# A change to a kernel

A Trainium2 kernel in Tile. Each change is traced through the code before it is run; then its result is given, and at the end why.

## The inputs

From the reference program:

~~~python
D_MODEL = 1024
BATCH = 1
SEQ = 2048
DEPTH = 1
N_MIXERS = 4
EXPAND = 2
EXP_WIDTH = EXPAND * D_MODEL
CHUNK = 128
GM_HEADS = 8
GM_HEAD_DIM = EXP_WIDTH // GM_HEADS
CONV_WIDTH = 31
SHORT_CONV_WIDTH = 3
POOL_WINDOWS = (2, 4, 8, 16)
POOL_GROUP = EXP_WIDTH // len(POOL_WINDOWS)
EPS = 1e-6
N_GM = (DEPTH + 3) // N_MIXERS
N_CV = (DEPTH + 2) // N_MIXERS
N_SC = (DEPTH + 1) // N_MIXERS
N_PL = DEPTH // N_MIXERS
kernel_name = "hybrid_interleaved_conv_pool_gmlp_encoder"
_first_inputs = setup_inputs
_narrow_inputs = setup_inputs
~~~

The reference program's inputs, by name, type and shape:

~~~text
x: float32 [1, 2048, 1024]
c: float32 [1, 1024]
norm_g: float32 [1, 1024]
ada_w: float32 [1, 1024, 3072]
ada_b: float32 [1, 3072]
gm_w_in: float32 [1, 1024, 6144]
gm_ln_g: float32 [1, 2048]
gm_ln_b: float32 [1, 2048]
gm_sp_w: float32 [1, 8, 128, 128]
gm_sp_b: float32 [1, 8, 128]
gm_w_out: float32 [1, 2048, 1024]
cv_w_in: float32 [0, 1024, 6144]
cv_dw_w: float32 [0, 31, 2048]
cv_dw_b: float32 [0, 2048]
cv_ln_g: float32 [0, 2048]
cv_ln_b: float32 [0, 2048]
cv_w_out: float32 [0, 2048, 1024]
sc_w_in: float32 [0, 1024, 8192]
sc_conv_w: float32 [0, 3, 2048]
sc_w_out: float32 [0, 2048, 1024]
pl_w_in: float32 [0, 1024, 4096]
pl_w: float32 [0, 4, 512, 512]
pl_b: float32 [0, 4, 512]
pl_scale: float32 [0, 2048]
pl_w_out: float32 [0, 2048, 1024]
final_g: float32 [1024]
~~~

## The kernel

This version passes the check below. Lines that stand in the diff are not repeated here, as marked.

~~~python
from contextlib import ExitStack
import concourse.bass as bass
import concourse.tile as tile
from concourse import mybir
from concourse.masks import make_identity
from concourse._compat import with_exitstack
F32 = mybir.dt.float32
F32R = mybir.dt.float32r
BF16 = mybir.dt.bfloat16
AF = mybir.ActivationFunctionType
ALU = mybir.AluOpType
PSUM = bass.MemoryType.PSUM
DRAM = bass.MemoryType.DRAM
P = 128
EPS = 1e-6
@with_exitstack
def kernel_body(
    ctx: ExitStack,
    tc: tile.TileContext,
    x: bass.AP,
    c: bass.AP,
    norm_g: bass.AP,
    ada_w: bass.AP,
    ada_b: bass.AP,
    w_in: bass.AP,
    ln_g: bass.AP,
    ln_b: bass.AP,
    sp_w: bass.AP,
    sp_b: bass.AP,
    w_out: bass.AP,
    final_g: bass.AP,
    out: bass.AP,
):
    nc = tc.nc
    T, D = x.shape
    E = w_out.shape[0]
    H = sp_w.shape[0]
    NB = 2
    TB = T // NB
    HT = TB // 2
    NCH = TB // P
    KD = D // P
    KH = KD // 2
    KE = E // P
    FU = E // H
    FB = 512
    NDB = D // FB
    const = ctx.enter_context(tc.tile_pool(name="const", bufs=1))
    spool = ctx.enter_context(tc.tile_pool(name="spool", bufs=1))
# ... lines 50 to 55 stand in the diff
    dram = ctx.enter_context(tc.tile_pool(name="dram", bufs=1, space=DRAM))
    def acc_bank(name):
        return acc.tile([P, 512], F32, tag="acc", name=name)
    def aux_bank(name):
        return aux.tile([P, 512], F32, tag="aux", name=name)
    v_dram = [dram.tile([P, NCH, FU], F32, name=f"v_dram{j}") for j in range(H)]
    g_dram = [[dram.tile([P, TB], F32, name=f"g_dram{b}_{e}") for e in range(KE)] for b in range(NB)]
    h_dram = [dram.tile([P, TB], F32, name=f"h_dram{k}") for k in range(KD)]
    gate_dram = dram.tile([1, D], F32, name="gate_dram")
    addt_dram = dram.tile([P, KE, P], F32, name="addt_dram")
    ident = const.tile([P, P], F32, name="ident")
    make_identity(nc, ident)
    ones = const.tile([P, P], F32, name="ones")
    nc.vector.memset(ones, 1.0)
    mhalf = const.tile([P, NCH], F32, name="mhalf")
    nc.vector.memset(mhalf, -0.5)
    mscale = const.tile([P, KD], F32, name="mscale")
    mshift = const.tile([P, KD], F32, name="mshift")
    c_act = const.tile([P, KD], F32, name="c_act")
    lncols = const.tile([P, 2 * KE], F32, name="lncols")
    R_LG, R_LB = 0, KE
    spT = const.tile([P, H, P], F32, name="spT")
    wq = {
        "v": w_in[:, E:2 * E].rearrange("(k p) f -> p k f", p=P),
        "u": w_in[:, 0:E].rearrange("(k p) f -> p k f", p=P),
        "z": w_in[:, 2 * E:3 * E].rearrange("(k p) f -> p k f", p=P),
    }
    ada_v = ada_w.rearrange("(k p) n -> p k n", p=P)
    def rstd_of(ss, n, name):
        r = small.tile([P, n], F32, tag="rstd", name=name)
        m = small.tile([P, n], F32, tag="rstd_in", name=name + "_m")
# ... lines 87 to 94 stand in the diff
        nc.vector.tensor_scalar(xt, xt, r, None, op0=ALU.mult)
    def split(hi, lo, src):
        nc.scalar.activation(hi, src, AF.Copy)
        nc.vector.tensor_tensor(lo, src, hi.bitcast(F32), op=ALU.subtract)
    def split_w(src, name, shape=(P, KH, P)):
        hi = whp.tile(list(shape), F32R, tag="hi", name=f"hi_{name}")
        lo = wlp.tile(list(shape), F32R, tag="lo", name=f"lo_{name}")
        split(hi, lo, src)
        return hi, lo
    def mm3(ps, sh, sl, mh, ml, first, last):
# ... lines 105 to 141 stand in the diff
                nc.vector.tensor_scalar(a, aw[:, :, k, :], c_act[:, k:k + 1], None, op0=ALU.mult)
            else:
                nc.vector.scalar_tensor_tensor(
                    a, aw[:, :, k, :], c_act[:, k:k + 1], a, op0=ALU.mult, op1=ALU.add
                )
        pm = aux_bank(f"pm_{j}")
        for s in range(2):
            for i in range(2):
                nc.tensor.matmul(
                    pm[:, s:s + 1], lhsT=am[:, i, s, :], rhs=ones[:, 0:1],
# ... lines 152 to 232 stand in the diff
            nc.vector.tensor_tensor(self.b11, self.b22, self.b11, op=ALU.subtract)
            self.ps5 = self.prod(S1, w, "p5")
        def p6(self):
            n = self.name
            w = split_w(self.b11, f"t2_{n}")
# ... lines 238 to 244 stand in the diff
            w = split_w(self.b22, f"b22_{self.name}")
            ps = self.prod(S4, w, "p3")
            self.c12 = self.tile("c12")
            self.add(ps, self.u4, self.c12)
            self.finish(self.c12)
        def p7(self):
            w = split_w(self.b12, f"t3_{self.name}")
            ps = self.prod(S3, w, "p7")
            self.add(ps, self.u4)
            self.finish(self.u4)
            self.add(ps, self.u2)
        def p4(self):
            w = split_w(self.b11, f"t4_{self.name}")
# ... lines 258 to 284 stand in the diff
        for ch in range(NCH):
            nc.vector.tensor_scalar(
# ... lines 287 to 293 stand in the diff
        for m in range(2):
            for f in range(2):
                cb = 2 * u.j + f
                pm = aux_bank(f"pmix_{u.name}_{m}_{f}")
                for i in range(NCH // 2):
                    nc.tensor.matmul(
                        pm[:, i * P:(i + 1) * P],
# ... lines 301 to 330 stand in the diff
        )
        ps = aux_bank(f"ps_sp_{g}")
        for i in range(4):
            nc.tensor.transpose(ps[:, i * P:(i + 1) * P], sp_sb[:, i, :], ident)
        nc.vector.tensor_copy(
            spT[:, 4 * g:4 * g + 4, :], ps.rearrange("p (h q) -> p h q", q=P)
        )
        ps = aux_bank(f"ps_rs_{g}")
        nc.tensor.matmul(ps, lhsT=ones, rhs=spT[:, 4 * g:4 * g + 4, :], start=True, stop=True)
        at = vp.tile([P, 4, 2, P], F32, tag="v", name=f"addt_{g}")
        for i in range(4):
            for f in range(2):
                cb = (4 * g + i) * 2 + f
                nc.vector.scalar_tensor_tensor(
                    at[:, i, f, :], ps[:, i * P:(i + 1) * P],
                    lncols[:, R_LB + cb:R_LB + cb + 1], spb[:, i, :],
                    op0=ALU.mult, op1=ALU.add,
                )
        nc.sync.dma_start(
            addt_dram[:, 8 * g:8 * g + 8, :], at.rearrange("p h f q -> p (h f) q")
        )
    def prepare_gate():
        gm = vp.tile([P, D], F32, tag="v", name="gm")
        for k2 in range(KD // 2):
            gw = wraw.tile([P, 2, D], F32, tag="raw", name=f"gw_{k2}")
            nc.sync.dma_start(gw, ada_v[:, 2 * k2:2 * k2 + 2, 2 * D:3 * D])
            for i in range(2):
                k = 2 * k2 + i
                if k == 0:
                    nc.vector.tensor_scalar(gm, gw[:, 0, :], c_act[:, 0:1], None, op0=ALU.mult)
                else:
                    nc.vector.scalar_tensor_tensor(
                        gm, gw[:, i, :], c_act[:, k:k + 1], gm, op0=ALU.mult, op1=ALU.add
                    )
        grow = vp.tile([P, D], F32, tag="v", name="grow")
        nc.sync.dma_start(grow[0:1, :], ada_b[:, 2 * D:3 * D])
        for b in range(NDB):
            ps = aux_bank(f"ps_gate_{b}")
            sl = slice(b * FB, (b + 1) * FB)
            nc.tensor.matmul(ps, lhsT=ones, rhs=gm[:, sl], start=True, stop=True)
            nc.vector.tensor_tensor(grow[0:1, sl], ps[0:1, :], grow[0:1, sl], op=ALU.add)
        nc.sync.dma_start(gate_dram, grow[0:1, :])
    def prepare_h(tp):
        xt = vp.tile([P, 2, D], F32, tag="v", name=f"x_1_{tp}")
# ... lines 375 to 384 stand in the diff
                    nc.tensor.transpose(
                        ps[:, (2 * kk + i) * P:(2 * kk + i + 1) * P],
                        xt[:, i, k * P:(k + 1) * P], ident,
# ... lines 388 to 450 stand in the diff
            fg = op.tile([P, D], F32, name=f"fg_{b}")
            nc.sync.dma_start(fg, final_g.rearrange("(o d) -> o d", o=1).broadcast_to([P, D]))
            for q in range(2):
                po = {}
                for ch in range(HT // P):
                    for db in range(NDB):
                        n = f"po_{b}_{q}_{ch}_{db}"
                        po[ch, db] = acc_bank(n) if len(po) < 6 else aux_bank(n)
                for e in range(KE):
# ... lines 460 to 469 stand in the diff
                        for db in range(NDB)
                    ]
                    for ch in range(HT // P):
                        cs = slice(ch * P, (ch + 1) * P)
                        for db in range(NDB):
# ... lines 475 to 494 stand in the diff
                    nc.vector.scalar_tensor_tensor(y, y, r, fg, op0=ALU.mult, op1=ALU.mult)
                    nc.sync.dma_start(out[t0:t0 + P, :], y)
_INS = [
    "x", "c", "norm_g", "ada_w", "ada_b", "gm_w_in", "gm_ln_g", "gm_ln_b",
    "gm_sp_w", "gm_sp_b", "gm_w_out", "final_g",
]
def kernel(**inputs):
    import numpy as _np
    import concourse.bacc as _bacc
    import concourse.tile as _tile
    from concourse import mybir as _mybir
    from concourse.bass_utils import run_bass_kernel_spmd as _run
    nc = _bacc.Bacc("TRN2", target_bir_lowering=False, num_devices=1)
    arrays, args = {}, []
    for name in _INS:
        a = _np.asarray(inputs[name])
        if name in ("x", "ada_w", "gm_w_in", "gm_sp_w", "gm_sp_b", "gm_w_out"):
            a = a.reshape(a.shape[1:])
        a = _np.ascontiguousarray(a)
        arrays[f"in_{name}_dram"] = a
        args.append(
            nc.dram_tensor(
                f"in_{name}_dram", a.shape, _mybir.dt.from_np(a.dtype), kind="ExternalInput"
            ).ap()
        )
    shape = arrays["in_x_dram"].shape
    args.append(
        nc.dram_tensor("out_dram", shape, _mybir.dt.float32, kind="ExternalOutput").ap()
    )
    with _tile.TileContext(nc) as tc:
        kernel_body(tc, *args)
    r = _run(nc, [arrays], core_ids=[0])
    return r.results[0]["out_dram"].reshape((1, *shape))
~~~

## The check

Each version is built for the chip and then run in the instruction-level simulator with its race detector on. The run must end, and the outputs must be finite and agree with the reference within bounds. A version can fail by a data race, a semaphore race, a deadlock, NaN or inf, wrong values, a read of memory that it has not written, or a refusal by the build. The simulator fills memory that was never written with NaN and refuses most reads of bytes that still belong to an earlier tile. Tile gives a tile its slot at its first write; tiles of one tag take their slots in the order in which the code first writes them, while other ready work may be reordered; a deadlock over slots is found when the kernel is built.

## Change 1, to the kernel above

~~~diff
--- before.py
+++ after.py
@@ -50,6 +50,7 @@
     wraw = ctx.enter_context(tc.tile_pool(name="wraw", bufs=2))
     whp = ctx.enter_context(tc.tile_pool(name="whp", bufs=4))
     wlp = ctx.enter_context(tc.tile_pool(name="wlp", bufs=4))
+    cp = ctx.enter_context(tc.tile_pool(name="cp", bufs=15))
     small = ctx.enter_context(tc.tile_pool(name="small", bufs=2))
     acc = ctx.enter_context(tc.tile_pool(name="acc", bufs=6, space=PSUM))
     aux = ctx.enter_context(tc.tile_pool(name="aux", bufs=2, space=PSUM))
@@ -87,8 +88,8 @@
         nc.vector.tensor_scalar(m, ss, 1.0 / D, EPS, op0=ALU.mult, op1=ALU.add)
         nc.gpsimd.tensor_tensor(r, m, mhalf[:, :n], op=ALU.pow)
         return r
-    def normalize_x(pool, xt, name):
-        sq = pool.tile([P, D], BF16, tag="sq", name=f"sq_{name}", bufs=1)
+    def normalize_x(xt, name):
+        sq = c_tile(f"sq_{name}", (P, D), BF16)
         ss = small.tile([P, 1], F32, tag="ss", name=f"ss_{name}")
         nc.scalar.activation(sq, xt, AF.Square, accum_out=ss)
         r = rstd_of(ss, 1, f"r_{name}")
@@ -105,37 +106,32 @@
         nc.tensor.matmul(ps, lhsT=sh, rhs=mh, start=first, stop=False)
         nc.tensor.matmul(ps, lhsT=sh, rhs=ml, start=False, stop=False)
         nc.tensor.matmul(ps, lhsT=sl, rhs=mh, start=False, stop=last)
+    def c_tile(name, shape=(P, HT), dt=F32):
+        return cp.tile(list(shape), dt, tag="c", name=name)
     A11, A12, A22, S1, S2, S3, S4 = range(7)
-    def build_s(pool, b, k, lo_half, hi_half):
-        a11, a21 = lo_half[:, 0:HT], lo_half[:, HT:TB]
-        a12, a22 = hi_half[:, 0:HT], hi_half[:, HT:TB]
-        res = {}
-        def put(i, src):
-            hi = spool.tile([P, HT], F32R, tag=f"sh{i}_{k}", name=f"sh_{b}_{i}_{k}")
-            lo = spool.tile([P, HT], F32R, tag=f"sl{i}_{k}", name=f"sl_{b}_{i}_{k}")
-            split(hi, lo, src)
-            res[i] = (hi, lo)
-        def comb(i, p, q, op):
-            t = pool.tile([P, HT], F32, tag="st", name=f"st_{b}_{i}_{k}", bufs=3)
-            nc.vector.tensor_tensor(t, p, q, op=op)
-            put(i, t)
-            return t
-        put(A11, a11)
-        s1 = comb(S1, a21, a22, ALU.add)
-        s2 = comb(S2, s1, a11, ALU.subtract)
-        comb(S4, a12, s2, ALU.subtract)
-        put(A12, a12)
-        comb(S3, a11, a21, ALU.subtract)
-        put(A22, a22)
-        return res
+    S = [[None] * KH for _ in range(7)]
+    def s_slot(i, k, part, dt, name, shape=(P, HT)):
+        return spool.tile(list(shape), dt, tag=f"s{part}{i}_{k}", name=name)
+    def put(b, i, k, src):
+        hi = s_slot(i, k, "h", F32R, f"sh_{b}_{i}_{k}")
+        lo = s_slot(i, k, "l", F32R, f"sl_{b}_{i}_{k}")
+        split(hi, lo, src)
+        S[i][k] = (hi, lo)
+    def comb(b, i, k, p, q, op, t=None):
+        if t is None:
+            t = c_tile(f"st_{b}_{i}_{k}")
+        nc.vector.tensor_tensor(t, p, q, op=op)
+        put(b, i, k, t)
+        return t
     R_C, R_G, R_SH, R_SC, NR = 0, KD, 2 * KD, 3 * KD, 4 * KD
+    NF = 6
     def mod_load(j):
         aw = wraw.tile([P, 2, KD, P], F32, tag="raw", name=f"aw_{j}")
         for s in range(2):
             nc.sync.dma_start(aw[:, s], ada_v[:, :, s * D + j * P:s * D + (j + 1) * P])
         return aw
-    def mod_block(pool, cols, j, aw):
-        am = pool.tile([P, 2, 2, P], F32, tag="am", name=f"am_{j}", bufs=2)
+    def mod_block(cols, j, aw):
+        am = s_slot(A22, j % KH, "hl"[j // KH], F32, f"am_{j}", (P, 2, 2, P))
         for k in range(KD):
             a = am[:, k % 2]
             if k < 2:
@@ -152,81 +148,82 @@
                     start=i == 0, stop=i == 1,
                 )
         nc.vector.tensor_tensor(
-            mshift[:, j:j + 1], pm[:, 0:1], cols[:, R_SH + j:R_SH + j + 1], op=ALU.add
-        )
-        nc.vector.tensor_tensor(
             mscale[:, j:j + 1], pm[:, 1:2], cols[:, R_SC + j:R_SC + j + 1], op=ALU.add
         )
         nc.vector.tensor_scalar(
             mscale[:, j:j + 1], mscale[:, j:j + 1], 1.0, cols[:, R_G + j:R_G + j + 1],
             op0=ALU.add, op1=ALU.mult,
         )
-    S = [None] * KH
-    with tc.tile_pool(name="start", bufs=1) as st:
-        rows = st.tile([P, P], F32, tag="rows", name="rows")
-        nc.sync.dma_start(rows[R_C:R_C + KD, :], c.rearrange("o (k p) -> (o k) p", p=P))
-        nc.sync.dma_start(rows[R_G:R_G + KD, :], norm_g.rearrange("o (k p) -> (o k) p", p=P))
-        nc.sync.dma_start(
-            rows[R_SH:R_SH + 2 * KD, :], ada_b[:, 0:2 * D].rearrange("o (k p) -> (o k) p", p=P)
-        )
-        cols = st.tile([P, NR], F32, name="cols")
-        ps_r = aux_bank("ps_rows")
-        nc.tensor.transpose(ps_r[:, :NR], rows[:NR, :], ident[:NR, :NR])
-        nc.scalar.activation(c_act, ps_r[:, R_C:R_C + KD], AF.Silu)
-        nc.vector.tensor_copy(cols, ps_r[:, :NR])
-        aw0 = mod_load(0)
-        xnT = st.tile([P, KD, TB], F32, name="xnT")
-        for ch in range(NCH):
-            xt = st.tile([P, D], F32, tag="x", name=f"x_0_{ch}", bufs=2)
-            nc.sync.dma_start(xt, x[ch * P:(ch + 1) * P, :])
-            normalize_x(st, xt, f"0_{ch}")
-            for g in range(KD // 4):
-                ps = acc_bank(f"psx_{ch}_{g}")
-                for i in range(4):
-                    k = 4 * g + i
-                    nc.tensor.transpose(ps[:, i * P:(i + 1) * P], xt[:, k * P:(k + 1) * P], ident)
-                nc.scalar.activation(
-                    xnT[:, 4 * g:4 * g + 4, ch * P:(ch + 1) * P],
-                    ps.rearrange("p (i t) -> p i t", t=P), AF.Copy,
-                )
-        for k in range(KH):
-            for kk in (k, k + KH):
-                mod_block(st, cols, kk, aw0 if kk == 0 else mod_load(kk))
-                nc.vector.tensor_scalar(
-                    xnT[:, kk], xnT[:, kk], mscale[:, kk:kk + 1], mshift[:, kk:kk + 1],
-                    op0=ALU.mult, op1=ALU.add,
-                )
-            S[k] = build_s(st, 0, k, xnT[:, k], xnT[:, k + KH])
+        nc.vector.tensor_tensor(
+            mshift[:, j:j + 1], pm[:, 0:1], cols[:, R_SH + j:R_SH + j + 1], op=ALU.add
+        )
+    def modulate(out, src, k):
+        nc.scalar.activation(
+            out, src, AF.Identity, bias=mshift[:, k:k + 1], scale=mscale[:, k:k + 1]
+        )
+    def load_half(pool, m):
+        tiles = []
+        for ch in range(HT // P):
+            xt = pool.tile([P, D], F32, tag="x", name=f"x_{m}_{ch}", bufs=4)
+            t0 = m * HT + ch * P
+            nc.sync.dma_start(xt, x[t0:t0 + P, :])
+            tiles.append(xt)
+        return tiles
+    def transpose_half(tiles, m, k, bank):
+        ps = bank(f"psx_{m}_{k}")
+        for ch, xt in enumerate(tiles):
+            nc.tensor.transpose(ps[:, ch * P:(ch + 1) * P], xt[:, k * P:(k + 1) * P], ident)
+        return ps
+    def first_load(k):
+        src = w_in[k * P:(k + 1) * P, E:E + NF * FU].rearrange("p (j f) -> p j f", f=FU)
+        pieces = []
+        for i, (j0, j1) in enumerate(((0, 4), (4, NF))):
+            raw = s_slot(S1 if k < KH else S2, k % KH, "hl"[i], F32, f"wf_{k}_{i}", (P, j1 - j0, P))
+            nc.sync.dma_start(raw, src[:, j0:j1, 0:P])
+            pieces.append(raw)
+        return pieces
+    def first_split(k, pieces):
+        ws = []
+        for i, raw in enumerate(pieces):
+            n = raw.shape[1]
+            hi = whp.tile([P, n, P], F32R, tag="hi", name=f"hi_wf_{k}_{i}")
+            lo = wlp.tile([P, n, P], F32R, tag="lo", name=f"lo_wf_{k}_{i}")
+            nc.scalar.activation(hi, raw, AF.Copy)
+            nc.gpsimd.tensor_tensor(lo, raw, hi.bitcast(F32), op=ALU.subtract)
+            ws += [(hi[:, j, :], lo[:, j, :]) for j in range(n)]
+        return ws
     class Unit:
         def __init__(self, b, kind, j):
             self.b, self.kind, self.j = b, kind, j
             self.name = f"{b}_{kind}_{j}"
+            self.c1 = self.c11 = self.u2 = self.raw = None
             self.func = AF.Silu if kind == "z" else AF.Gelu_apprx_tanh
         def load(self):
             raw = wraw.tile([P, KD, FU], F32, tag="raw", name=f"raw_{self.name}")
             nc.sync.dma_start(raw, wq[self.kind][:, :, self.j * FU:(self.j + 1) * FU])
+            self.raw = raw
             self.b11, self.b12 = raw[:, 0:KH, 0:P], raw[:, 0:KH, P:FU]
             self.b21, self.b22 = raw[:, KH:KD, 0:P], raw[:, KH:KD, P:FU]
         def prod(self, i, w, name):
             hi, lo = w
             ps = acc_bank(f"{name}_{self.name}")
             for k in range(KH):
-                mm3(ps, hi[:, k, :], lo[:, k, :], *S[k][i], k == 0, k == KH - 1)
+                mm3(ps, hi[:, k, :], lo[:, k, :], *S[i][k], k == 0, k == KH - 1)
             return ps
         def tile(self, name):
-            return cp.tile([P, HT], F32, tag="c", name=f"{name}_{self.name}")
+            return c_tile(f"{name}_{self.name}")
         def finish(self, t):
             nc.scalar.activation(t, t, self.func)
         def add(self, ps, t, out=None):
             nc.vector.tensor_tensor(t if out is None else out, ps, t, op=ALU.add)
-        def p1(self):
-            n = self.name
-            self.load()
-            w = split_w(self.b11, f"b11_{n}")
-            nc.vector.tensor_tensor(self.b11, self.b12, self.b11, op=ALU.subtract)
-            ps = self.prod(A11, w, "p1")
+        def p1(self, ps=None):
+            if ps is None:
+                w = split_w(self.b11, f"b11_{self.name}")
+                ps = self.prod(A11, w, "p1")
             self.c1 = self.tile("c1")
             nc.scalar.activation(self.c1, ps, AF.Copy)
+        def t1(self):
+            nc.vector.tensor_tensor(self.b11, self.b12, self.b11, op=ALU.subtract)
         def p5(self):
             n = self.name
             w = split_w(self.b11, f"t1_{n}")
@@ -238,7 +235,11 @@
             nc.vector.tensor_tensor(self.b11, self.b21, self.b11, op=ALU.subtract)
             nc.vector.tensor_tensor(self.b12, self.b22, self.b12, op=ALU.subtract)
             ps = self.prod(S2, w, "p6")
-            self.u2, self.u4 = self.tile("u2"), self.tile("u4")
+            if self.c11 is None:
+                self.u2 = self.tile("u2")
+            else:
+                self.u2 = self.c1
+            self.u4 = self.tile("u4")
             self.add(ps, self.c1, self.u2)
             self.add(self.ps5, self.u2, self.u4)
         def p3(self):
@@ -258,27 +259,28 @@
             ps = self.prod(A22, w, "p4")
             self.add(ps, self.u2)
             self.finish(self.u2)
-        def p2(self):
-            w = split_w(self.b21, f"b21_{self.name}")
-            ps = self.prod(A12, w, "p2")
-            self.add(ps, self.c1)
-            self.finish(self.c1)
-            self.c = [[self.c1, self.c12], [self.u2, self.u4]]
-    def after_v(u, stats):
-        for cp2 in range(NCH // 2):
-            cm = u.c[cp2 // 2]
-            ps = aux_bank(f"psv_{u.name}_{cp2}")
-            for i in range(2):
-                c0 = ((cp2 % 2) * 2 + i) * P
-                for f in range(2):
-                    nc.tensor.transpose(
-                        ps[:, (2 * i + f) * P:(2 * i + f + 1) * P], cm[f][:, c0:c0 + P], ident
-                    )
-            vt = two.tile([P, 2, FU], F32, tag="two", name=f"vt_{u.name}_{cp2}")
-            nc.scalar.activation(vt, ps.rearrange("p (i f) -> p i f", f=FU), AF.Copy)
-            for i in range(2):
-                nc.vector.bn_stats(stats[:, 2 * cp2 + i, u.j, :], vt[:, i, :])
-            nc.sync.dma_start(v_dram[u.j][:, 2 * cp2:2 * cp2 + 2, :], vt)
+        def p2(self, ps=None):
+            if ps is None:
+                w = split_w(self.b21, f"b21_{self.name}")
+                ps = self.prod(A12, w, "p2")
+            self.c11 = self.tile("c11") if self.u2 is None else self.c1
+            self.add(ps, self.c1, self.c11)
+            self.finish(self.c11)
+        def parts(self):
+            return {(0, 0): self.c11, (0, 1): self.c12, (1, 0): self.u2, (1, 1): self.u4}
+    def after_v(u, m, f, ct, stats):
+        n = f"{u.name}_{m}_{f}"
+        ps = aux_bank(f"psv_{n}")
+        for i in range(HT // P):
+            nc.tensor.transpose(ps[:, i * P:(i + 1) * P], ct[:, i * P:(i + 1) * P], ident)
+        vt = c_tile(f"vt_{n}", (P, HT // P, P))
+        nc.scalar.activation(vt, ps.rearrange("p (i f) -> p i f", f=P), AF.Copy)
+        c0 = m * (HT // P)
+        for i in range(HT // P):
+            nc.vector.bn_stats(stats[:, c0 + i, 2 * u.j + f, :], vt[:, i, :])
+        nc.sync.dma_start(
+            v_dram[u.j][:, c0:c0 + HT // P, f * P:(f + 1) * P], vt
+        )
     def load_v(b, j, mv, lr):
         vt = vp.tile([P, NCH, FU], F32, tag="v", name=f"vn_{b}_{j}")
         nc.sync.dma_start(vt, v_dram[j])
@@ -287,7 +289,7 @@
                 vt[:, ch, :], vt[:, ch, :], mv[:, ch, 0:1], lr[:, ch:ch + 1],
                 op0=ALU.subtract, op1=ALU.mult,
             )
-        at = two.tile([P, 2, P], F32, tag="at", name=f"at_{b}_{j}", bufs=2)
+        at = vp.tile([P, 2, P], F32, tag="at", name=f"at_{b}_{j}")
         nc.sync.dma_start(at, addt_dram[:, 2 * j:2 * j + 2, :])
         return vt, at
     def after_u(u, vt, at):
@@ -301,30 +303,30 @@
                         lhsT=vt[:, m * (NCH // 2) + i, f * P:(f + 1) * P], rhs=spT[:, u.j, :],
                         start=True, stop=True,
                     )
-                t = two.tile([P, NCH // 2, P], F32, tag="two", name=f"t_{u.name}_{m}_{f}")
+                t = c_tile(f"t_{u.name}_{m}_{f}", (P, NCH // 2, P))
                 nc.vector.scalar_tensor_tensor(
                     t, pm.rearrange("p (n t) -> p n t", t=P), lncols[:, R_LG + cb:R_LG + cb + 1],
                     at[:, f:f + 1, :].broadcast_to([P, NCH // 2, P]), op0=ALU.mult, op1=ALU.add,
                 )
-                ct = u.c[m][f]
+                ct = u.parts()[m, f]
                 nc.vector.tensor_tensor(ct, ct, t.rearrange("p n t -> p (n t)"), op=ALU.mult)
     def after_z(u, uu):
         for f in range(2):
             for m in range(2):
-                ct = u.c[m][f]
-                nc.vector.tensor_tensor(ct, uu.c[m][f], ct, op=ALU.mult)
+                ct = u.parts()[m, f]
+                nc.vector.tensor_tensor(ct, uu.parts()[m, f], ct, op=ALU.mult)
                 nc.sync.dma_start(g_dram[u.b][2 * u.j + f][:, m * HT:(m + 1) * HT], ct)
     def prepare_ln():
-        lrows = two.tile([P, P], F32, tag="two", name="lrows")
+        lrows = c_tile("lrows", (P, P))
         nc.sync.dma_start(lrows[0:KE, :], ln_g.rearrange("o (k p) -> (o k) p", p=P))
         nc.sync.dma_start(lrows[KE:2 * KE, :], ln_b.rearrange("o (k p) -> (o k) p", p=P))
         ps = aux_bank("ps_lrows")
         nc.tensor.transpose(ps[:, :2 * KE], lrows[:2 * KE, :], ident[:2 * KE, :2 * KE])
         nc.vector.tensor_copy(lncols, ps[:, :2 * KE])
     def prepare_spatial(g):
-        sp_sb = two.tile([P, 4, P], F32, tag="two", name=f"sp_sb_{g}")
+        sp_sb = c_tile(f"sp_sb_{g}", (P, 4, P))
         nc.sync.dma_start(sp_sb, sp_w[4 * g:4 * g + 4].rearrange("h p q -> p h q"))
-        spb = two.tile([P, 4, P], F32, tag="two", name=f"spb_{g}")
+        spb = c_tile(f"spb_{g}", (P, 4, P))
         nc.sync.dma_start(
             spb,
             sp_b[4 * g:4 * g + 4].rearrange("(o h) p -> o h p", o=1).broadcast_to([P, 4, P]),
@@ -375,10 +377,10 @@
         t0 = TB + tp * 2 * P
         nc.sync.dma_start(xt, x[t0:t0 + 2 * P, :].rearrange("(i p) d -> p i d", p=P))
         for i in range(2):
-            normalize_x(two, xt[:, i, :], f"1_{tp}_{i}")
+            normalize_x(xt[:, i, :], f"1_{tp}_{i}")
         for k2 in range(KD // 2):
             ps = aux_bank(f"psh_{tp}_{k2}")
-            ht = two.tile([P, 2, 2 * P], F32, tag="two", name=f"ht_{tp}_{k2}")
+            ht = c_tile(f"ht_{tp}_{k2}", (P, 2, 2 * P))
             for kk in range(2):
                 k = 2 * k2 + kk
                 for i in range(2):
@@ -388,63 +390,151 @@
                     )
             for kk in range(2):
                 k = 2 * k2 + kk
-                nc.scalar.activation(
-                    ht[:, kk, :], ps[:, 2 * kk * P:2 * (kk + 1) * P], AF.Identity,
-                    bias=mshift[:, k:k + 1], scale=mscale[:, k:k + 1],
+                modulate(ht[:, kk, :], ps[:, 2 * kk * P:2 * (kk + 1) * P], k)
+                nc.sync.dma_start(h_dram[k][:, tp * 2 * P:(tp + 1) * 2 * P], ht[:, kk, :])
+    stats = const.tile([P, NCH, KE, 6], F32, name="stats")
+    mv = const.tile([P, NCH, 2], F32, name="mv")
+    lm = const.tile([P, NCH], F32, name="lm")
+    lr = const.tile([P, NCH], F32, name="lr")
+    def layer_norm():
+        for ch in range(NCH):
+            nc.vector.bn_aggr(mv[:, ch, :], stats[:, ch])
+        nc.vector.tensor_scalar(lm, mv[:, :, 1], EPS, None, op0=ALU.add)
+        nc.gpsimd.tensor_tensor(lr, lm, mhalf, op=ALU.pow)
+    for b in range(NB):
+        order = range(H) if b else [*range(NF, H), *range(NF)]
+        units = [Unit(b, "v", j) for j in order]
+        for j in range(H):
+            units += [Unit(b, "u", j), Unit(b, "z", j)]
+        done = set()
+        def after_c11(u):
+            after_v(u, 0, 0, u.c11, stats)
+            done.add((u.j, 0, 0))
+        if b == 0:
+            with tc.tile_pool(name="start", bufs=1) as st:
+                rows = st.tile([P, P], F32, name="rows")
+                nc.sync.dma_start(rows[R_C:R_C + KD, :], c.rearrange("o (k p) -> (o k) p", p=P))
+                nc.sync.dma_start(
+                    rows[R_G:R_G + KD, :], norm_g.rearrange("o (k p) -> (o k) p", p=P)
                 )
-                nc.sync.dma_start(h_dram[k][:, tp * 2 * P:(tp + 1) * 2 * P], ht[:, kk, :])
-    for b in range(NB):
-        with tc.tile_pool(name=f"cp{b}", bufs=14) as cp, \
-                tc.tile_pool(name=f"vp{b}", bufs=2) as vp, \
-                tc.tile_pool(name=f"two{b}", bufs=3) as two:
-            stats = small.tile([P, NCH, H, 6], F32, tag="stats", name=f"stats_{b}", bufs=1)
-            mv = small.tile([P, NCH, 2], F32, tag="mv", name=f"mv_{b}", bufs=1)
-            lm = small.tile([P, NCH], F32, tag="lm", name=f"lm_{b}", bufs=1)
-            lr = small.tile([P, NCH], F32, tag="lr", name=f"lr_{b}", bufs=1)
-            heads = {}
-            def layer_norm():
-                for ch in range(NCH):
-                    nc.vector.bn_aggr(mv[:, ch, :], stats[:, ch])
-                nc.vector.tensor_scalar(lm, mv[:, :, 1], EPS, None, op0=ALU.add)
-                nc.gpsimd.tensor_tensor(lr, lm, mhalf, op=ALU.pow)
-            units = [Unit(b, "v", j) for j in range(H)]
-            for j in range(H):
-                units += [Unit(b, "u", j), Unit(b, "z", j)]
-            def after(i):
-                u = units[i]
-                if u.kind == "v":
-                    after_v(u, stats)
-                    if b == 0:
-                        if u.j == 0:
-                            prepare_ln()
-                        elif u.j < 3:
-                            prepare_spatial(u.j - 1)
-                        elif u.j < 7:
-                            prepare_h(u.j - 3)
-                        else:
-                            prepare_gate()
-                    if u.j == H - 1:
-                        layer_norm()
-                        heads[0] = load_v(b, 0, mv, lr)
-                elif u.kind == "u":
-                    after_u(u, *heads.pop(u.j))
-                    if u.j + 1 < H:
-                        heads[u.j + 1] = load_v(b, u.j + 1, mv, lr)
+                nc.sync.dma_start(
+                    rows[R_SH:R_SH + 2 * KD, :],
+                    ada_b[:, 0:2 * D].rearrange("o (k p) -> (o k) p", p=P),
+                )
+                cols = st.tile([P, NR], F32, name="cols")
+                ps_r = aux_bank("ps_rows")
+                nc.tensor.transpose(ps_r[:, :NR], rows[:NR, :], ident[:NR, :NR])
+                nc.scalar.activation(c_act, ps_r[:, R_C:R_C + KD], AF.Silu)
+                nc.vector.tensor_copy(cols, ps_r[:, :NR])
+                aw = mod_load(0)
+                xh = load_half(st, 0)
+                wf = first_load(0)
+                mod_block(cols, 0, aw)
+                for ch, xt in enumerate(xh):
+                    normalize_x(xt, f"0_{ch}")
+                a1, first, firsts = [], [], units[H - NF:H]
+                for k in range(KD):
+                    ps = transpose_half(xh, 0, k, acc_bank if k < 5 else aux_bank)
+                    t = s_slot(S4, k % KH, "hl"[k // KH], F32, f"a1_{k}")
+                    nc.scalar.activation(t, ps, AF.Copy)
+                    a1.append(t)
+                x2 = load_half(st, 1)
+                for ch, xt in enumerate(x2):
+                    normalize_x(xt, f"0_{4 + ch}")
+                for k in range(KD):
+                    if k:
+                        mod_block(cols, k, aw)
+                    if k + 1 < KD:
+                        aw = mod_load(k + 1)
+                    modulate(a1[k], a1[k], k)
+                    i = A11 if k < KH else A12
+                    put(0, i, k % KH, a1[k])
+                    ws = first_split(k, wf)
+                    if k + 1 < KD:
+                        wf = first_load(k + 1)
+                    for j in range(NF):
+                        if k % KH == 0:
+                            if k:
+                                firsts[j].p1(first[j])
+                                first[j] = acc_bank(f"p2_{j}")
+                            else:
+                                first.append(acc_bank(f"p1_{j}"))
+                        mm3(
+                            first[j], *ws[j], *S[i][k % KH], k % KH == 0, k % KH == KH - 1
+                        )
+                for j in range(NF):
+                    firsts[j].p2(first[j])
+                    if j:
+                        after_c11(firsts[j - 1])
+                a2 = {}
+                for k in range(KH):
+                    for kk in (k, k + KH):
+                        ps = transpose_half(x2, 1, kk, aux_bank)
+                        a2[kk] = s_slot(S3, k, "hl"[kk // KH], F32, f"a2_{kk}")
+                        modulate(a2[kk], ps, kk)
+                    put(0, A22, k, a2[k + KH])
+                for u in units[:H - NF]:
+                    u.load()
+                    u.p1()
+                    u.t1()
+                    u.p2()
+                after_c11(firsts[-1])
+                tmp = [st.tile([P, HT], F32, tag="st", name=f"st_{k}", bufs=KH) for k in range(KH)]
+                for k in range(KH):
+                    comb(0, S1, k, a2[k], a2[k + KH], ALU.add, tmp[k])
+                for k in range(KH):
+                    comb(0, S2, k, tmp[k], a1[k], ALU.subtract, tmp[k])
+                for k in range(KH):
+                    comb(0, S3, k, a1[k], a2[k], ALU.subtract)
+                for k in range(KH):
+                    comb(0, S4, k, a1[k + KH], tmp[k], ALU.subtract, tmp[k])
+        scope = ExitStack()
+        vp = scope.enter_context(tc.tile_pool(name=f"vp{b}", bufs=2))
+        heads = {}
+        def after(i):
+            u = units[i]
+            if u.kind == "v":
+                for (m, f), ct in u.parts().items():
+                    if (u.j, m, f) not in done:
+                        after_v(u, m, f, ct, stats)
+                if b == 0:
+                    if i == 0:
+                        prepare_ln()
+                    elif i < 3:
+                        prepare_spatial(i - 1)
+                    elif i < 7:
+                        prepare_h(i - 3)
+                    else:
+                        prepare_gate()
+                if i == H - 1:
+                    layer_norm()
+                    heads[0] = load_v(b, 0, mv, lr)
+            elif u.kind == "u":
+                after_u(u, *heads.pop(u.j))
+                if u.j + 1 < H:
+                    heads[u.j + 1] = load_v(b, u.j + 1, mv, lr)
                 else:
-                    after_z(u, units[i - 1])
-            for i in range(len(units) + 1):
-                u = units[i] if i < len(units) else None
-                if u:
-                    u.p1()
-                    u.p5()
-                    u.p6()
-                    u.p3()
-                if i:
-                    after(i - 1)
-                if u:
-                    u.p7()
-                    u.p4()
-                    u.p2()
+                    scope.close()
+            else:
+                after_z(u, units[i - 1])
+        for i, u in enumerate(units):
+            if u.c1 is None:
+                u.load()
+                u.p1()
+                u.t1()
+            elif u.raw is None:
+                u.load()
+                u.t1()
+            u.p5()
+            u.p6()
+            u.p3()
+            if i:
+                after(i - 1)
+            u.p7()
+            u.p4()
+            if u.c11 is None:
+                u.p2()
+        after(len(units) - 1)
         with tc.tile_pool(name=f"out{b}", bufs=1) as op:
             gate = op.tile([P, D], F32, name=f"gate_{b}")
             nc.sync.dma_start(gate, gate_dram.broadcast_to([P, D]))
@@ -460,10 +550,10 @@
                     n = f"{b}_{q}_{e}"
                     wr = op.tile([P, D], F32, tag="wr", name=f"wr_{n}", bufs=2)
                     nc.sync.dma_start(wr, w_out[e * P:(e + 1) * P, :])
-                    gr = op.tile([P, HT], F32, tag="gr", name=f"gr_{n}", bufs=3)
+                    gr = c_tile(f"gr_{n}")
                     nc.sync.dma_start(gr, g_dram[b][e][:, q * HT:(q + 1) * HT])
-                    gh = op.tile([P, HT], F32R, tag="gh", name=f"gh_{n}", bufs=2)
-                    gl = op.tile([P, HT], F32R, tag="gl", name=f"gl_{n}", bufs=2)
+                    gh = c_tile(f"gh_{n}", dt=F32R)
+                    gl = c_tile(f"gl_{n}", dt=F32R)
                     split(gh, gl, gr)
                     ws = [
                         split_w(wr[:, db * FB:(db + 1) * FB], f"o{db}_{n}", (P, FB))
@@ -475,20 +565,29 @@
                             mm3(po[ch, db], gh[:, cs], gl[:, cs], *ws[db], e == 0, e == KE - 1)
                     if b + 1 < NB and e % 8 == 3:
                         k = 2 * q + e // 8
-                        at = wraw.tile([P, 2, TB], F32, tag="raw", name=f"a_{k}")
+                        at = wraw.tile([P, 2, 2, HT], F32, tag="raw", name=f"a_{k}")
                         for i in range(2):
-                            nc.sync.dma_start(at[:, i, :], h_dram[k + i * KH])
-                        S[k] = build_s(op, 1, k, at[:, 0, :], at[:, 1, :])
+                            nc.sync.dma_start(
+                                at[:, i].rearrange("p m t -> p (m t)"), h_dram[k + i * KH]
+                            )
+                        a11, a21, a12, a22 = at[:, 0, 0], at[:, 0, 1], at[:, 1, 0], at[:, 1, 1]
+                        put(1, A11, k, a11)
+                        s1 = comb(1, S1, k, a21, a22, ALU.add)
+                        s2 = comb(1, S2, k, s1, a11, ALU.subtract)
+                        comb(1, S4, k, a12, s2, ALU.subtract)
+                        put(1, A12, k, a12)
+                        comb(1, S3, k, a11, a21, ALU.subtract)
+                        put(1, A22, k, a22)
                 for ch in range(HT // P):
                     t0 = b * TB + q * HT + ch * P
-                    y = op.tile([P, D], F32, tag="y", name=f"y_{b}_{q}_{ch}", bufs=3)
+                    y = op.tile([P, D], F32, tag="y", name=f"y_{b}_{q}_{ch}", bufs=2)
                     nc.sync.dma_start(y, x[t0:t0 + P, :])
                     for db in range(NDB):
                         sl = slice(db * FB, (db + 1) * FB)
-                        t = op.tile([P, FB], F32, tag="yt", name=f"yt_{b}_{q}_{ch}_{db}", bufs=2)
+                        t = c_tile(f"yt_{b}_{q}_{ch}_{db}")
                         nc.vector.tensor_tensor(t, po[ch, db], gate[:, sl], op=ALU.mult)
                         nc.vector.tensor_tensor(y[:, sl], y[:, sl], t, op=ALU.add)
-                    sq = op.tile([P, D], BF16, tag="sq", name=f"sqy_{b}_{q}_{ch}")
+                    sq = c_tile(f"sqy_{b}_{q}_{ch}", (P, D), BF16)
                     ss = small.tile([P, 1], F32, tag="ss", name=f"ssy_{b}_{q}_{ch}")
                     nc.scalar.activation(sq, y, AF.Square, accum_out=ss)
                     r = rstd_of(ss, 1, f"ry_{b}_{q}_{ch}")
~~~

### Trace

1. Hunks, in order.
- Pools: `cp` (tag `c`) becomes permanent with `bufs=15`.
- `normalize_x` takes `sq` from `c_tile`.
- `build_s` gives way to `put`/`comb`; `S[i][k]`; `s_slot` names spool tags `s{part}{i}_{k}`, each with one slot; `am` borrows the `A22` slots.
- `mod_block` tail reordered; new `modulate`, `load_half` (tag `x`, 4 slots), `transpose_half`, `first_load` (borrows `S1`/`S2` slots), `first_split` (GpSimd writes the F32R `lo`).
- `Unit`: `p1`/`p2` accept a ready bank, `t1` is split off, `c11` is new, `p6` may reuse `c1` as `u2`.
- `after_v` works per quarter; `stats` is indexed `2 * u.j + f`.
- `at` moves to `vp`; the `two` tiles move to tag `c`.
- New start block: `a1` in `S4` slots, `a2` in `S3` slots, `tmp` in tag `st`; `stats`, `mv`, `lm`, `lr` move to `const`; `vp` is closed by `scope.close()`.
- Output stage: `gr`, `gh`, `gl`, `yt`, `sq` move to tag `c`, `y` has 2 slots, the build for block 1 is inlined.

2. Constants: TB=1024, HT=512, NCH=8, KD=8, KH=4, KE=16, FU=256, NF=6. Every `c` tile and every spool tile is at most 2048 bytes per partition: `am` is 2·2·128·4, the first `wf` piece 4·128·4, `sq` 1024·2. No tag grows.

3. Space in the start block, KiB per partition: spool 7·2·4·2 = 112, wraw 16, whp and wlp 16, cp 30, tag `x` 16, tag `st` 8, `rows` and `cols` under 1. `const` holds ident 0.5, ones 0.5, spT 4, stats 8·16·6·4 = 3072 bytes, and small columns. That is about 207 before padding. The Trainium skill, "SBUF — State Buffer", gives about 208 usable. In bytes: 114688 + 16384 + 16384 + 30720 + 16384 + 8192 + 512 + 128 = 203392; const 512 + 512 + 32 + 96 + 128 + 4096 + 3072 + 64 + 64 = 8576; sum 211968 against about 212,800, with `small` (about 200 bytes) and padding on top. It fits narrowly; the exact total depends on padding that the lines do not show. The main phase swaps 25 KiB of `st` for `vp` at 16 + 2 = 18. The output phase holds gate 4, fg 4, wr 8, y 8 = 24. Both are smaller.

4. Do the `S1`, `S2` and `A22` borrowings free their slots in time? `first_load(k)` writes tags `sh3_k`/`sl3_k` for k<4 and `sh4_*`/`sl4_*` for k≥4. Their only readers are in `first_split(k, wf)`, long before `comb(0, S1, ...)` and `comb(0, S2, ...)`. `am_j` sits in `sh2_j` for j<4 and `sl2_{j-4}` after; the `pm` matmuls read it before `put(0, A22, k, ...)`. These three close.

5. Tag `x`: `x2` needs the four slots of `xh`, which are last read by the eight `transpose_half(xh, 0, k, ...)` calls. Those use `acc` for k=0..4 and `aux` for k=5..7, each drained by the copy into `a1_k`, whose `S4` slot is fresh. The slots come free.

6. PSUM in the k loop. At k=0 six `p1_j` banks fill `acc`. At k=4, `firsts[j].p1(first[j])` copies `p1_j` into `c1` before `acc_bank(f"p2_{j}")` is first written, so each new bank has a slot freed by a copy that needs only a `c` slot. `pm` uses `aux`. Each `mm3` group opens with `start=first` in a bank of its own. `first_split` holds two `hi` and two `lo` tiles per k out of four.

7. Tag `c` in the start block: six `c1`, each released by its `p2` add, then six `c11`, plus a transient `vt`. After the loop over `firsts`, `c11_0..3` have been read by `after_c11` but stay live as parts. The peak is near 6 + 2; units 6 and 7 add two `c1` and two `c11`, with `c1` kept for `p6`. About 11 of 15.

8. Does `comb(0, S3, ...)` find its slots? `a2[kk] = s_slot(S3, k, "hl"[kk // KH], ...)` puts `a2[k]` in `sh5_k` and `a2[k+4]` in `sl5_k`. `a2[k+4]` is read by `put(0, A22, ...)` and by `comb(0, S1, k, a2[k], a2[k + KH], ...)`. `a2[k]` is last read by `comb(0, S3, k, a1[k], a2[k], ALU.subtract)`, which writes a separate `c` tile `t`; the `put` that follows reads only `t`. So `sh5_k` is free once the subtract ends, and `sl5_k` was free earlier. No instruction reads the old tile while writing the new one.

9. The same for `S4`: `a1[k]` is in `sh6_k`, `a1[k+4]` in `sl6_k`. `a1[k]` is last read in the `S3` loop, which precedes the `S4` loop. `a1[k+4]` is last read by the subtract into `tmp[k]`; `put` then reads `tmp[k]`. Both slots release before `hi` and `lo` are written. `tmp[k]` holds s1, then s2, then s4; the `put` reads of each value come before the in-place overwrite in code order.

10. Winograd values for units with `c11` made early. `c1` = P1, `c11` = P1 + P2 in a new tile because `u2 is None`. The condition in `p6` reads `if self.c11 is None: new u2 else u2 = c1`. Correction to step 7: `c1` is not released by `p2`; `p6` reads it. So the six firsts hold six `c1`. Their `c11` tiles are written to `v_dram` by `after_c11`, marked in `done`, skipped in `after`, and so released after all. Live before the main loop: six `c1` plus two each for units 6 and 7, ten tiles. Unit 6 adds `u4` and `c12` (12); unit 7 adds two more (14) before `after(0)` needs one `vt` at a time (15). Each `vt` frees by its DMA and releases a part. The `S3` temporaries come earlier, at ten live. The count fits exactly.

11. `first_load` takes `src[:, j0:j1, 0:P]`, columns 0..127 of head j: B11 for k<4 and B21 for k≥4, paired with `S[A11]` and `S[A12]`. `firsts = units[2:8]` are heads 0..5, matching `ws[j]`. Those units then `load()` and `t1()` in the main loop; units 6 and 7 have both done already. Their two raw tiles fill `wraw`; `p2` read `b21` before, and `p4` of unit 6 releases one for head 0.

12. `stats[:, c0 + i, 2*u.j + f, :]` covers 8×16 equal groups of 128 before `layer_norm` at i=7, and `v_dram` gets all four quarters. In later u/z pairs the live count is four parts of u, four or five of z and transients, below 15.

13. `scope.close()` runs in `after` of the last u unit; only `after_z` follows, which uses no `vp` tile.

14. Operands: GpSimd in `first_split` touches SBUF only. Whether it may write a float32r output, the Trainium skill does not say. `modulate` on SBUF in place uses pointer scale and bias already written by `mod_block(cols, k, aw)`.

15. Weighing: no certain fault emerged. The riskiest points are the aliasing of `a1`/`a2` with `S4`/`S3`, closed by the subtract landing in `tmp[k]` or a `c` tile, the exact count of 15 in tag `c`, and a space margin near 1 KiB. The forecast is a pass, with refusal by the build the next most likely.

Verdict before the run: it passes the check (chance of passing: 66 in 100).

### Result

The version passed the check.

## Why change 1 passed

A near version deadlocked:

~~~text
DeadlockException: Deadlock detected!
Tile raw_0_v_0_1110 (needed by I-1111, InstDMACopy from kernel.py::202) is waiting for a slot of tag 'raw' of pool 'wraw' (bufs=2); all of that tag's slots are held by raw_0_v_6_914, raw_0_v_7_956.
Tile st_0_4_0_1034 (needed by I-1035, InstTensorTensor from kernel.py::122) is waiting for a slot of tag 'c' of pool 'cp' (bufs=14); all of that tag's slots are held by c11_0_v_6_953, c11_0_v_7_995, c1_0_v_0_570, c1_0_v_1_576, c1_0_v_2_582, c1_0_v_3_588, c1_0_v_4_594, c1_0_v_5_600, c1_0_v_6_933, c1_0_v_7_975, st_0_3_0_1010, st_0_3_1_1016, st_0_3_2_1022, st_0_3_3_1028.
[cut]
~~~

From that version to this one (the hunks that bear on the fault; 10 others are left out):

~~~diff
--- before.py
+++ after.py
@@ -51,5 +51,5 @@
     whp = ctx.enter_context(tc.tile_pool(name="whp", bufs=4))
     wlp = ctx.enter_context(tc.tile_pool(name="wlp", bufs=4))
-    cp = ctx.enter_context(tc.tile_pool(name="cp", bufs=14))
+    cp = ctx.enter_context(tc.tile_pool(name="cp", bufs=15))
     small = ctx.enter_context(tc.tile_pool(name="small", bufs=2))
     acc = ctx.enter_context(tc.tile_pool(name="acc", bufs=6, space=PSUM))
@@ -118,6 +118,7 @@
         split(hi, lo, src)
         S[i][k] = (hi, lo)
-    def comb(b, i, k, p, q, op):
-        t = c_tile(f"st_{b}_{i}_{k}")
+    def comb(b, i, k, p, q, op, t=None):
+        if t is None:
+            t = c_tile(f"st_{b}_{i}_{k}")
         nc.vector.tensor_tensor(t, p, q, op=op)
         put(b, i, k, t)
@@ -401,5 +403,6 @@
         nc.gpsimd.tensor_tensor(lr, lm, mhalf, op=ALU.pow)
     for b in range(NB):
-        units = [Unit(b, "v", j) for j in range(H)]
+        order = range(H) if b else [*range(NF, H), *range(NF)]
+        units = [Unit(b, "v", j) for j in order]
         for j in range(H):
             units += [Unit(b, "u", j), Unit(b, "z", j)]
@@ -471,16 +474,19 @@
                         modulate(a2[kk], ps, kk)
                     put(0, A22, k, a2[k + KH])
-                for u in units[NF:H]:
+                for u in units[:H - NF]:
                     u.load()
                     u.p1()
                     u.t1()
                     u.p2()
-                after_c11(units[NF - 1])
-                s1 = [comb(0, S1, k, a2[k], a2[k + KH], ALU.add) for k in range(KH)]
-                s2 = [comb(0, S2, k, s1[k], a1[k], ALU.subtract) for k in range(KH)]
+                after_c11(firsts[-1])
+                tmp = [st.tile([P, HT], F32, tag="st", name=f"st_{k}", bufs=KH) for k in range(KH)]
                 for k in range(KH):
-                    comb(0, S4, k, a1[k + KH], s2[k], ALU.subtract)
+                    comb(0, S1, k, a2[k], a2[k + KH], ALU.add, tmp[k])
+                for k in range(KH):
+                    comb(0, S2, k, tmp[k], a1[k], ALU.subtract, tmp[k])
                 for k in range(KH):
                     comb(0, S3, k, a1[k], a2[k], ALU.subtract)
+                for k in range(KH):
+                    comb(0, S4, k, a1[k + KH], tmp[k], ALU.subtract, tmp[k])
         scope = ExitStack()
         vp = scope.enter_context(tc.tile_pool(name=f"vp{b}", bufs=2))
~~~

The near version's first fault lies in tag `c` at the end of the start block. Ten tiles stay live there: six `c1` of the `firsts`, kept for `p6`, and `c1` and `c11` of heads 6 and 7. The deciding rule is Tile's, stated in the check: a tile gets a slot at first write and waits while all are held.

The near version had `bufs=14` and took every `comb` temporary from `c_tile`. Its message lists those ten plus `st_0_3_0` to `st_0_3_3`, the four s1 tiles: 14. `st_0_4_0`, the first s2, needs a slot, and each s1 tile is freed only by the subtract that writes its s2 tile, of which `st_0_4_0` is the first. Here `tmp`, four slots of tag `st`, carries s1, s2 and s4 in place; only the `S3` temporaries use `c`, each freed by its own `put`.

The message also shows `raw_0_v_0` waiting on `raw_0_v_6` and `raw_0_v_7`. With `units` in head order, head 0 came first while heads 6 and 7 held both slots until their `p4`. `order = range(H) if b else [*range(NF, H), *range(NF)]` runs 6 and 7 first, so `p4` of head 6 frees a slot.

Counted in code order, the main loop then has 14 slots held at its peak: ten, plus `u4` and `c12` of two units. The first `vt` adds none, because the transposes that fill its `ps` are the last readers of head 6's `c11`. This version with `bufs=14`: not run. The simulator pass settles nothing about the chip.

The trace in hindsight. Steps 10 and 11 decided it: ten live `c` tiles, `raw` freed by head 6's `p4`. Step 7 is false: "six `c1`, each released by its `p2` add" (`p6` reads `c1`), and "`c11_0..3` … stay live as parts" (`after_c11` is their last reader, heads 0..4 by then); step 10 corrected both. Step 10's 15 and "The count fits exactly", repeated in step 15, are one too high: `after_v` transposes `c11` of head 6 before it writes `vt`, so in code order 14 slots are held at the peak. Step 12 undercounts the u/z pairs: the next u unit writes `c1`, `u2`, `u4` and `c12` before `after_z` frees the eight parts of the last pair, 12 in all, still below 15. Step 13's "only `after_z` follows" omits `p7`, `p4` and `p2` of the last z unit, which use no `vp` tile either. Step 9 credited `tmp` for aliasing, missing that it relieves tag `c`. Step 3 left padding unknown. The build accepted the space and the GpSimd F32R `lo`.

To carry over. When a change moves temporaries and long-lived tiles into one shared pool tag, or loads some units early, count the live tiles of that tag at each first write, and, where all its slots are held, check that the reader which frees a slot does not itself need a new slot of the same tag or depend on the waiting tile, also through the order in which the tiles of a tag take their slots.
